# A change to a kernel

A Trainium2 kernel in raw Bass. Each change is traced through the code before it is run; then its result is given, and at the end why.

## The inputs

From the reference program:

~~~python
D_MODEL = 1024
BATCH = 1
SEQ = 256
DEPTH = 1
CHUNK = 64
Q_BLOCK = 128
N_MEM = 256
EPS = 1e-6
SB_HD = 128
SB_HEADS = D_MODEL // SB_HD
SB_W = SB_HEADS * SB_HD
ML_HEADS = 4
ML_HD = D_MODEL // ML_HEADS
ML_W = ML_HEADS * ML_HD
X_HEADS = 4
X_HD = D_MODEL // X_HEADS
X_W = X_HEADS * X_HD
CONV_W = 4
D_FF = 4 * D_MODEL
N_BRANCH = 3
IN_SIZES = (SB_W, SB_W, SB_W, ML_W, ML_W, ML_W, ML_W, ML_HEADS, ML_HEADS, X_W, N_BRANCH * D_MODEL)
IN_SPLITS = tuple(int(v) for v in np.cumsum(IN_SIZES)[:-1])
N_IN = int(sum(IN_SIZES))
HEAD_DIM = 64
N_ATT_HEADS = 12
ATT_WIDTH = N_ATT_HEADS * HEAD_DIM
DILATED_PATTERNS = ((128, 1), (512, 4), (2048, 16))
ATT_BLOCK = 128
SSM_EXPAND = 2
SSM_INNER = SSM_EXPAND * D_MODEL
SSM_HEAD_DIM = 64
SSM_HEADS = SSM_INNER // SSM_HEAD_DIM
SSM_GROUPS = 8
SSM_STATE = 128
SSM_CONV = 4
SSM_CHUNK = 128
CONV_DIM = SSM_INNER + 2 * SSM_GROUPS * SSM_STATE
FFN_HIDDEN = 4 * D_MODEL
N_BRANCHES = 2
IN_PROJ_WIDTH = sum(IN_SPLITS_2)
def setup_inputs(seed=0):
    out = dict(first_inputs(seed))
    for name, value in second_inputs(seed + 1).items():
        if name != "x":
            out[name + "_2"] = value
    return out
def setup_inputs(seed=0):
    import zlib
    import numpy as np
    out = dict(_drawn_inputs(seed))
    spreads = {}
    factors = {'g_mix': 3.634,
     'b_gate': 8.0,
     'conv_b': 64.0,
     'ml_norm_g': 40.872,
     'g_mem': 8.0,
     'q_norm_g': 8.0,
     'k_norm_g': 8.0,
     'g_mlp': 8.453,
     'b_gate_2': 200.0,
     'conv_b_2': 200.0,
     'norm_mix_pre_w_2': 8.0,
     'dt_bias_2': 3.97,
     'd_skip_2': 64.0,
     'ssm_norm_w_2': 64.0,
     'norm_mix_post_w_2': 64.0,
     'norm_ffn_pre_w_2': 64.0,
     'norm_ffn_post_w_2': 64.0,
     'a_log_2': 3.349}
    for name, (base, spread) in spreads.items():
        noise = np.random.default_rng([zlib.crc32(name.encode()), seed]).standard_normal(out[name].shape)
        drawn = base * np.exp(spread * noise) if base else spread * noise
        out[name] = jnp.asarray(drawn.astype(out[name].dtype))
    for name, factor in factors.items():
        out[name] = (out[name] * factor).astype(out[name].dtype)
    return out
~~~

## The kernel

This version passes the check below. Parts that the changes do not touch are left out, as marked.

~~~python
import concourse.bass as bass
from concourse import mybir
from contextlib import ExitStack
FP32 = mybir.dt.float32
FP32R = mybir.dt.float32r
ALU = mybir.AluOpType
ACT = mybir.ActivationFunctionType
AXX = mybir.AxisListType.X
P = 128
T = 256
D = 1024
KT = D // P
CW = 256
EPS = 1e-6
SLOTS = 3
STAGES = (("cross", 12), ("stick", 12), ("mlstm", 16), ("gx", 8), ("gs", 8), ("gm", 8), ("out", 4), ("up", 16),
          ("down", 16), ("att", 9), ("ssm", 24), ("ga", 8), ("gq", 12), ("out2", 4), ("up2", 16), ("down2", 16))
def unit_tables():
# ... lines 19 to 25 stand in the diff
SBQ, SBK, SBV, MLQ, MLK, MLV, MLO, MLI = (n * D for n in range(8))
XQ = MLI + 8
GATE = XQ + D
AQ, AK, AV = 0, 768, 1536
SZ = 2304
# ... lines 31 to 33 left out
SDT = SC + 1024
GATE2 = SDT + 32
H0, M0, Y0 = 0, 8, 16
H2, M2 = M0, H0
YSB, YML, YX = Y0, Y0 + 8, Y0 + 16
YAT, YSS = Y0, Y0 + 6
U0 = 8
SQ = 4400
OPND = 40
TAB = 40 * KT + 20
PARAM_TILES = (
# ... lines 45 to 51 stand in the diff
    col = {}
    for t, tile in enumerate(PARAM_TILES):
        at = 0
        for name, rows in tile:
            col[name] = t * P + at
# ... lines 57 to 65 left out
def build(nc, a, out):
    ctx = ExitStack()
    with ctx:
# ... lines 69 to 71 left out
        def S(name):
            if name not in sems:
                sems[name] = ctx.enter_context(nc.semaphore(name))
            return sems[name]
        raw = sb("raw", [P, SLOTS, KT, CW])
        w_hi = sb("w_hi", [P, SLOTS, KT, CW], FP32R)
        w_lo = sb("w_lo", [P, SLOTS, KT, CW], FP32R)
        x_hi = sb("x_hi", [P, OPND, T], FP32R)
        x_lo = sb("x_lo", [P, OPND, T], FP32R)
        res = sb("res", [P, KT, T])
        mix = sb("mix", [P, KT, T])
# ... lines 83 to 97 left out
        def cells(at, *dims):
            n = 1
            for d in dims:
                n *= d
            v = arena[:, at:at + n]
            if len(dims) == 2:
                return v.rearrange("p (a b) -> p a b", a=dims[0])
            if len(dims) == 3:
                return v.rearrange("p (a b c) -> p a b c", a=dims[0], b=dims[1])
            return v
        def bank(b, *dims):
            v = ps[:, b, :]
            if len(dims) == 3:
                return v[:, 0:dims[0] * dims[1] * dims[2]].rearrange("p (a b c) -> p a b c", a=dims[0], b=dims[1])
            if len(dims) == 2:
                return v[:, 0:dims[0] * dims[1]].rearrange("p (a b) -> p a b", a=dims[0])
            return v[:, 0:dims[0]]
        def pc(name, k=0):
            return pcol[:, col[name] + k:col[name] + k + 1]
        def rows(t, at, n):
            return t[:, at:at + n, :]
        def need(eng, name, n):
            if n > 0:
                eng.wait_ge(S(name), n)
# ... lines 122 to 135 left out
        w_in, w_in2 = a["w_in"][0], a["w_in_2"][0]
        def cols_of(w, k0, nk, at, n=CW):
            return w[k0 * P:(k0 + nk) * P, at:at + n].rearrange("(k p) n -> p k n", p=P)
        def halves(w, k0, at, nk=KT):
            h = nk // 2
            return [(cols_of(w, k0 + n, h, at), n, h, 0, CW) for n in (h, 0)]
        def load(eng, u, parts):
            s = u % SLOTS
            need(eng, f"w_split{s}", u // SLOTS)
            for src, k0, nk, c0, nc_ in parts:
                name = f"w_early{u}_{k0}" if u < 2 else f"w_in{s}"
                eng.dma_start(raw[:, s, k0:k0 + nk, c0:c0 + nc_], src).then_inc(S(name), 16)
        def split_hi(act, u):
            s, n = u % SLOTS, u // SLOTS
            act.wait_ge(S(f"w_in{s}"), n * 32 + (32 if s == 2 else 0))
            need(act, f"unit{s}", n)
            nc.scalar.copy(w_hi[:, s], raw[:, s]).then_inc(S(f"w_hi{s}"), 1)
        def split_lo(dve, u):
            s = u % SLOTS
            dve.wait_ge(S(f"w_hi{s}"), u // SLOTS + 1)
            nc.vector.tensor_tensor(w_lo[:, s], raw[:, s], w_hi[:, s].bitcast(FP32), ALU.subtract)\
                .then_inc(S(f"w_split{s}"), 1)
        def finished(eng, u):
            eng.wait_ge(S(f"unit{u % SLOTS}"), u // SLOTS + 1)
        def evacuated(eng, u):
            eng.wait_ge(S(f"bank{u % SLOTS}"), BANKED[u] + 1)
        def taken(u):
            return S(f"bank{u % SLOTS}")
        def unit_bank(u):
            return bank(u % SLOTS, 2, CW)
        def products(pe, u, o, at, tok, nk=KT, out_=None, start=True, stop=True, lo=None, k0=0):
            s = u % SLOTS
            dst = unit_bank(u)[:, o] if out_ is None else out_
            for k in range(k0, nk):
                if lo is not None:
                    name, before, per = lo
                    pe.wait_ge(S(name), before + k // per + 1)
                for m, (wt, xt) in enumerate(((w_hi, x_hi), (w_hi, x_lo), (w_lo, x_hi))):
                    if tok:
                        l, r = xt[:, at + k, o * P:(o + 1) * P], wt[:, s, k, :]
                    else:
                        l, r = wt[:, s, k, o * P:(o + 1) * P], xt[:, at + k, :]
                    last = nc.tensor.matmul(dst, l, r, start=start and k == 0 and m == 0,
                                            stop=stop and k == nk - 1 and m == 2)
            return last
# ... lines 181 to 189 left out
        g_out, g_arow, g_bsum, g_top, g_one = (cells(5120, 2, T)[0:4], *(cells(n, T)[0:4] for n in (5632, 5888, 6144, 6400)))
        g_lf, g_zf, g_zi = (cells(n, T)[0:4] for n in (6656, 6912, 7168))
        s_q, s_k, s_v, s_e, s_p, s_n, s_ls = (cells(0, 2, T), cells(512, 2, T), cells(1024, 2, T), cells(1536, 2, 384),
                                              cells(2304, 2, 384), cells(3072, 2, 384), cells(3840, 2, 384))
        m_qkp, m_cv, m_v, m_o = cells(4608, 4, 260), cells(5648, 4, T), cells(6672, 2, T), cells(0, 2, T)
# ... lines 195 to 200 stand in the diff
        d_xp, d_cv, d_z = cells(0, 4, 260), cells(1040, 4, T), cells(2064, 2, T)
        d_ab, d_cb, d_xd, d_ec, d_sq, d_r, d_y = (cells(3584, 4, T), cells(4624, 384), cells(5008, 2, T), cells(5520, 4, 384),
                                                  cells(2576, 2, T), cells(3088, T), cells(7056, 2, T))
        y_f, y_g, y_res = cells(0, 2, D), cells(2048, D), cells(4400, 2, D)
        y_sq = [cells(n, 512) for n in (3072, 3584, 6448, 6960)]
# ... lines 206 to 209 left out
        def wide(w):
            return w.rearrange("p k n -> p (k n)").rearrange("p (k n) -> p k n", k=4)
        def y_cols(c):
            return slice(c * 512, (c + 1) * 512)
# ... lines 214 to 225 left out
        def U(stage, i, n=0, per=1):
            return BASE[stage] + per * i + n
        def cross_units(i):
            k, second, third = (U("cross", i, n, 3) for n in range(3))
            return (k, third, second) if i == 0 else (k, second, third)
        block = ctx.enter_context(nc.Block())
        @block.sync
        def _(sp):
# ... lines 234 to 243 stand in the diff
            def deep(stage, w):
                for i in range(16):
                    load(sp, U(stage, i), halves(w, i % 4 * KT, i // 4 * CW))
            quarters(memt, a["mem_t"], "mem_in")
            for i in range(4):
# ... lines 249 to 257 left out
                else:
                    load(sp, k, mem_k)
                    load(sp, q, x_q)
                    load(sp, v, mem_v)
            for i in range(4):
                for n, c in enumerate((SBQ, SBK, SBV)):
                    load(sp, U("stick", i, n, 3), halves(w_in, 0, i * CW + c))
# ... lines 265 to 273 stand in the diff
            for i in range(3):
                for n, c in enumerate((AQ, AK, AV)):
                    load(sp, U("att", i, n, 3), halves(w_in2, 0, i * CW + c))
            for i in range(8):
                load(sp, U("ssm", i, 0, 3), halves(w_in2, 0, i * CW + SX))
# ... lines 279 to 290 left out
            for b in range(16):
                u = U("down2", b)
                sp.wait_ge(S(f"w_split{u % SLOTS}"), u // SLOTS)
                for k in (0, 2):
                    k0 = b % 8 * 4 + k
                    sp.dma_start(wide(raw[:, u % SLOTS])[:, k:k + 2], cols_of(a["w_down_2"][0], k0, 2, b // 8 * 512, 512))\
                        .then_inc(S(f"w_in{u % SLOTS}"), 16)
            for b in range(4):
                t, v = b // 2, y_cols(b % 2)
                sp.wait_ge(S("y_ready"), b + 1)
                sp.dma_start(out[0, t * P:(t + 1) * P, v], y_f[:, t, v]).then_inc(S("y_out"), 16)
            sp.wait_ge(S("y_out"), 64)
        @block.gpsimd
        def _(pool):
            nc.gpsimd.memset(eps, EPS).then_inc(S("eps"), 1)
            nc.gpsimd.memset(ones, 1.0).then_inc(S("ones"), 1)
            pool.wait_ge(S("thin_rows"), 1)
            pool.dma_start(a["rows"][0:2, 0:4].rearrange("r h t -> h r t"), g_out).then_inc(S("thin_out"), 16)
            pool.wait_ge(S("thin_out"), 16)
            pool.wait_ge(S("y_lo"), 8)
            for j in range(4):
# ... lines 312 to 317 stand in the diff
            pool.wait_ge(S("n_lo"), 2 * KT)
            bias(0)
            pool.wait_ge(S("thin_rows"), 2)
            pool.dma_start(a["rows"][2], t_acs).then_inc(S("thin_out"), 16)
            pool.wait_ge(S("thin_out"), 32)
# ... lines 323 to 325 left out
            for j in range(8):
# ... lines 327 to 329 left out
                pool.dma_start(d_ab, a["rows"][2, 4 * j:4 * j + 4, :].partition_broadcast(P)).then_inc(S("rnn_bc"), 16)
            pool.wait_ge(S("r_post"), KT)
            pool.dma_start(y_g, a["norm_ffn_post_w_2"][0].partition_broadcast(P)).then_inc(S("y_g"), 16)
        @block.scalar
        def _(act):
# ... lines 335 to 340 left out
            def tables():
                act.preload_act_table_set("natural_log_exp_and_others")
            def evac(u, dst, func=ACT.Copy):
                finished(act, u)
                A(dst, unit_bank(u), func).then_inc(taken(u), 1)
            def split():
                split_hi(act, next(ahead))
# ... lines 348 to 356 left out
            def early_hi(u):
                next(ahead)
                for n in (0, 4):
                    act.wait_ge(S(f"w_early{u}_{n}"), 16)
                    A(w_hi[:, u, n:n + 4], raw[:, u, n:n + 4], ACT.Copy)\
                        .then_inc(S(f"w_hi{u}_half" if n == 0 else f"w_hi{u}"), 1)
            def x_square(b):
                v = slice(2 * b, 2 * b + 2)
                A(mix[:, v], res[:, v], ACT.Square).then_inc(S("x_sq"), 1)
            def x_normed(b):
                act.wait_ge(S("x_n"), b + 1)
                A(rows(x_hi, H0 + 2 * b, 2), mix[:, 2 * b:2 * b + 2], ACT.Copy).then_inc(S("xn_hi"), 1)
# ... lines 369 to 371 left out
            inv_rms(mem_row, bank(6, T), D).then_inc(S("mem_rs"), 1)
            early_hi(1)
            for b in range(4):
# ... lines 375 to 377 left out
                last.then_inc(S("x_hi"), 1)
# ... lines 379 to 399 left out
            inv_rms(x_row, bank(7, T), D).then_inc(S("x_rs"), 1)
            cross_v(0)
            act.wait_ge(S("tab"), 16)
            A(gate_hi, thin[:, :, 0:36], ACT.Copy).then_inc(S("thin_hi"), 1)
# ... lines 404 to 409 left out
            def cross(i, j):
# ... lines 411 to 430 left out
                A(rows(x_hi, 2 * j + YX, 2), bank(6, 2, T), ACT.Copy).then_inc(S("y_hi"), 1)
                if i < 4:
                    cross_v(i)
                else:
                    evac(U("cross", i, 2, 3), s_v)
                    A(x_hi[:, M0 + 3], cst[:, P:3 * P], ACT.Copy).then_inc(S("sums_r"), 1)
# ... lines 437 to 444 left out
            def stick_high(j):
                act.wait_ge(S("s_nm"), j + 1)
                A(n_hi, s_n, ACT.Copy).then_inc(S("s_nh"), 1)
# ... lines 448 to 450 left out
            def stick_out(j):
                act.wait_ge(S("s_y"), j + 1)
                A(rows(x_hi, 2 * j + YSB, 2), bank(7, 2, T), ACT.Copy).then_inc(S("y_hi"), 1)
# ... lines 454 to 472 left out
            def mlstm_silu(i):
                act.wait_ge(S("rnn_cv"), i + 1)
# ... lines 475 to 479 left out
            def mlstm_norm(j):
                act.wait_ge(S("rnn_ss"), j + 1)
                inv_rms(m_r, bank(6, T), T).then_inc(S("rnn_r"), 1)
            def mlstm_square(j):
                act.wait_ge(S("rnn_hm"), j + 1)
                A(m_sq, m_hm, ACT.Square).then_inc(S("rnn_sq"), 1)
            def mlstm_gate(j):
                evacuated(act, U("mlstm", j, 3, 4))
                A(m_o, m_o, ACT.Sigmoid).then_inc(S("m_o"), 1)
            def mlstm_out(j):
                act.wait_ge(S("rnn_y"), j + 1)
                A(rows(x_hi, 2 * j + YML, 2), m_hm, ACT.Copy).then_inc(S("y_hi"), 1)
# ... lines 492 to 507 left out
            for i in range(1, 4):
# ... lines 509 to 521 left out
                mlstm_out(i - 1)
                evac(U("mlstm", i, 3, 4), m_o)
            def gate(u, k, n, b_gate):
                finished(act, u)
                act.wait_ge(S("p_used"), n + 1)
# ... lines 527 to 555 stand in the diff
                for k in (2 * b, 2 * b + 1):
                    A(x_hi[:, at + k], src[:, k], ACT.Identity, scale=pc(g, k)).then_inc(S(name), 1)
            def inverse(n, power=-0.5):
                act.wait_ge(S("n_ss"), n + 1)
                chain(A(rs_row(), bank(7, T), ACT.Ln, bias=eps, scale=1.0 / D))
# ... lines 561 to 569 left out
            def turned(c):
                if c in (3, 5, 7, 9):
                    g = (c - 3) // 2
                    act.wait_ge(S("r_ct"), g + 1)
                    A(y_res[:, g // 2, y_cols(g % 2)], bank(7, 512), ACT.Copy).then_inc(S("r_turned"), 1)
            def hidden(stage, c0, extra=None, early=0):
                for c in range(16):
# ... lines 577 to 583 left out
                    else:
                        A(f, unit_bank(u), ACT.Relu).then_inc(taken(u), 1)
# ... lines 586 to 590 left out
                    A(rows(x_hi, 2 * c + U0, 2), cells(1024 + 512 * (c % 2), 2, T), ACT.Copy).then_inc(S("f_hi"), 1)
# ... lines 592 to 609 left out
            A(step_hi[:, :, 28:32], thin[:, :, 36:40], ACT.Copy).then_inc(S("thin_hi"), 1)
# ... lines 611 to 622 left out
            def att_turned(j):
                act.wait_ge(S("soft_t"), j + 5)
                A(a_pT, ps[:, 3:7, 0:384], ACT.Copy).then_inc(S("soft_pt"), 1)
            def att_out(j):
                act.wait_ge(S("soft_y"), j + 5)
                A(rows(x_hi, 2 * j + YAT, 2), bank(7, 2, T), ACT.Copy).then_inc(S("y_hi"), 1)
# ... lines 629 to 645 left out
            def ssm_silu(i):
                act.wait_ge(S("rnn_cv"), i + 5)
# ... lines 648 to 672 left out
            def ssm_out(j):
                act.wait_ge(S("rnn_y"), j + 5)
                A(rows(x_hi, 2 * j + YSS, 2), d_y, ACT.Copy).then_inc(S("y_hi"), 1)
# ... lines 676 to 690 left out
            for i in range(1, 8):
# ... lines 692 to 698 left out
                ssm_square(i - 1)
                ssm_z(i)
                tables()
                ssm_decay(i)
                if i == 7:
# ... lines 704 to 723 stand in the diff
                split()
                evacuated(act, U("out2", b))
                squares(mix, 2 * b)
            split()
            act.wait_ge(S("out_half"), 1)
            A(sq[:, 6], mix[:, 6], ACT.Square).then_inc(S("half_sq"), 1)
# ... lines 730 to 732 left out
            for k in range(KT):
                act.wait_ge(S("r_post"), k + 1)
                A(x_hi[:, H0 + k], res[:, k], ACT.Identity, scale=pc("norm_ffn_pre_w_2", k)).then_inc(S("n_hi"), 1)
# ... lines 736 to 759 left out
        def _(dve):
            ahead = iter(range(len(FILLED)))
            chain = Chain(dve, S("dve_chain"))
            V = nc.vector
            tt, ts, stt = V.tensor_tensor, V.tensor_scalar, V.scalar_tensor_tensor
            def split():
                split_lo(dve, next(ahead))
            def evac(u, dst):
                finished(dve, u)
                V.tensor_copy(dst, unit_bank(u)).then_inc(taken(u), 1)
# ... lines 770 to 772 left out
            def low(at, src, hi_name, n, lo_name, k=2):
                dve.wait_ge(S(hi_name), n)
                tt(rows(x_lo, at, k), src, rows(x_hi, at, k).bitcast(FP32), ALU.subtract).then_inc(S(lo_name), 1)
            for n, name in enumerate(("p_used", "q_proj", "deep0", "deep1")):
                V.memset(small[:, 200 + n:201 + n], 0.0).then_inc(S(name), 1)
            def mem_pair(b):
                dve.wait_ge(S("mem_sq"), b + 1)
                v = cells(2048, KT, T)
                tt(v[:, 2 * b], v[:, 2 * b], v[:, 2 * b + 1], ALU.add).then_inc(S("mem_pair"), 1)
            for b in range(4):
                v = slice(2 * b, 2 * b + 2)
                dve.wait_ge(S(f"mem_in{b // 2 * 4}"), 16)
                tt(cells(2048, KT, T)[:, v], memt[:, v], memt[:, v], ALU.mult).then_inc(S("mem_sq"), 1)
# ... lines 786 to 795 left out
            def early_lo(u):
                next(ahead)
                for n in (0, 4):
                    dve.wait_ge(S(f"w_hi{u}_half" if n == 0 else f"w_hi{u}"), 1)
                    tt(w_lo[:, u, n:n + 4], raw[:, u, n:n + 4], w_hi[:, u, n:n + 4].bitcast(FP32), ALU.subtract)\
                        .then_inc(S(f"w_lo{u}_half" if n == 0 else f"w_split{u}"), 1)
            early_lo(0)
            early_lo(1)
            for b in range(4):
                dve.wait_ge(S("x_hi"), b + 1)
# ... lines 806 to 808 left out
                last.then_inc(S("x_lo"), 1)
            def x_pair(b):
                dve.wait_ge(S("x_sq"), b + 1)
                tt(mix[:, 2 * b], mix[:, 2 * b], mix[:, 2 * b + 1], ALU.add).then_inc(S("x_pair"), 1)
# ... lines 813 to 816 left out
            def cross_q(i):
                u = cross_units(i)[1]
                finished(dve, u)
                tt(c_kq[:, 2:4], unit_bank(u), bc(x_row, 2), ALU.mult).then_inc(taken(u), 1)
            def cross_k(i):
# ... lines 822 to 828 left out
                else:
                    tt(c_kq[:, 0:2], unit_bank(u), bc(mem_row, 2), ALU.mult).then_inc(taken(u), 1)
            cross_k(0)
            dve.wait_ge(S("mem_ct"), 1)
            V.tensor_copy(mem_col, bank(5, 2, P)[:, :, 0:1].rearrange("p a b -> p (a b)")).then_inc(S("mem_col"), 1)
# ... lines 834 to 844 left out
            def gate_inputs():
                dve.wait_ge(S("thin_z"), 1)
                ts(g_zi, bank(7, T)[0:4], b_i, None, ALU.add)
                ts(g_zf, bank(7, T)[32:36], b_f, None, ALU.add).then_inc(S("thin_b"), 1)
# ... lines 849 to 862 left out
            def cross(i, j):
# ... lines 864 to 895 left out
                V.tensor_copy(c_pT, bank(5, 2, T)).then_inc(S("soft_pt"), 1)
# ... lines 897 to 904 left out
                if i == 4:
                    dve.wait_ge(S("thin_ct"), 1)
                    V.tensor_copy(acol, bank(7, 2, 4)).then_inc(S("thin_col"), 1)
# ... lines 908 to 951 left out
            def mlstm_pair(j):
                dve.wait_ge(S("rnn_sq"), j + 1)
                tt(m_sq[:, 0], m_sq[:, 0], m_sq[:, 1], ALU.add).then_inc(S("m_pair"), 1)
            def mlstm_conv(i):
# ... lines 956 to 960 left out
                last.then_inc(S("rnn_cv"), 1)
# ... lines 962 to 968 left out
            def mlstm_scores(j):
                dve.wait_ge(S("rnn_s"), j + 1)
                stt(m_sc, bank(3, 384), 1.0 / 16, m_w, ALU.mult, ALU.mult).then_inc(S("rnn_sc"), 1)
            def mlstm_divide(j):
                dve.wait_ge(S("m_den"), j + 1)
                dve.wait_ge(S("rnn_e"), j + 1)
                chain(stt(m_r, bank(4, T), -1.0, m_e, ALU.mult, ALU.max))
                chain(tt(m_r, m_r, bank(4, T), ALU.max))
                chain(V.reciprocal(m_r, m_r))
                dve.wait_ge(S("rnn_num"), j + 1)
                tt(m_hm, bank(5, 2, T), bc(m_r, 2), ALU.mult).then_inc(S("rnn_hm"), 1)
            def mlstm_scale(j):
                dve.wait_ge(S("rnn_r"), j + 1)
                for c in range(2):
                    last = stt(m_hm[:, c], m_hm[:, c], pc("ml_norm_g", 2 * j + c), m_r, ALU.mult, ALU.mult)
                chain(last)
            def mlstm_gate(j):
                dve.wait_ge(S("m_o"), j + 1)
                tt(m_hm, m_hm, m_o, ALU.mult).then_inc(S("rnn_y"), 1)
                low(2 * j + YML, m_hm, "y_hi", j + 9, "y_lo")
            split()
            dve.wait_ge(S("thin_out"), 16)
            V.memset(m_qkp[:, :, 0:3], 0.0).then_inc(S("m_pad"), 1)
# ... lines 992 to 1000 left out
            for i in range(1, 4):
# ... lines 1002 to 1004 left out
                evac(U("mlstm", i, 1, 4), m_qkp[:, 2:4, 3:259])
                split()
                mlstm_divide(i - 1)
                mlstm_conv(i)
# ... lines 1009 to 1015 stand in the diff
                dst = rows(mix, 2 * i, 2)
                evacuated(dve, u - 1)
# ... lines 1018 to 1044 stand in the diff
                    stt(x_lo[:, at + k], src[:, k], pc(g, k), x_hi[:, at + k].bitcast(FP32),
                        ALU.mult, ALU.subtract).then_inc(S(names[1]), 1)
            def pair(n, b):
                sq = cells(SQ, KT, T)
                dve.wait_ge(S("n_sq"), 4 * n + b + 1)
                tt(sq[:, 2 * b], sq[:, 2 * b], sq[:, 2 * b + 1], ALU.add).then_inc(S("n_pair"), 1)
                if n < 3 and b in (1, 2):
# ... lines 1052 to 1065 stand in the diff
                    if g is not None:
                        lower(dst, g, b, 0)
                    pair(n, b)
            def scaled(n, src, b):
                if b == 0:
                    dve.wait_ge(S("n_r"), n + 1)
                v = slice(2 * b, 2 * b + 2)
                tt(cells(2048, KT, T)[:, v], src[:, v], bc(rs_row(), 2), ALU.mult).then_inc(S("n_t"), 1)
            def added(g, b, before):
                dve.wait_ge(S("n_t"), before + b + 1)
# ... lines 1076 to 1082 stand in the diff
                    u = U(stage, c)
                    f, q = cells(512 * (c % 2), 2, T), cells(1024 + 512 * (c % 2), 2, T)
                    evacuated(dve, u)
                    chain(tt(q, f, bc(rs_row(), 2), ALU.mult))
                    tt(q, q, f, ALU.mult).then_inc(S("f_sq"), 1)
# ... lines 1088 to 1119 left out
            def step_sizes():
                dve.wait_ge(S("thin_z"), 2)
                ts(t_z, bank(7, T)[0:32], dtb, None, ALU.add).then_inc(S("thin_b"), 1)
# ... lines 1123 to 1126 left out
                V.tensor_tensor_scan(t_acs, t_one, t_la, 0.0, ALU.mult, ALU.add).then_inc(S("thin_rows"), 1)
            def step_columns():
                dve.wait_ge(S("thin_ct"), 2)
                V.tensor_copy(dtc, dt_columns()[:, 0])
                V.tensor_copy(acs, dt_columns()[:, 1]).then_inc(S("thin_col"), 1)
            def att_logits(j):
                dve.wait_ge(S("a_bias"), 16 * j + 16)
                dve.wait_ge(S("soft_lg"), j + 5)
                stt(a_p, ps[:, 3:7, 0:384], 0.125, a_bias, ALU.mult, ALU.add).then_inc(S("a_b"), 1)
                dve.wait_ge(S("a_b"), j + 1)
                V.tensor_reduce(ax[:, 0:4], a_p[:, :, 0:P], AXX, ALU.max, negate=True)
                V.tensor_reduce(ax[:, 4:8], a_p[:, :, P:384], AXX, ALU.max, negate=True).then_inc(S("soft_mx"), 1)
# ... lines 1139 to 1147 left out
            for n, dst in enumerate((a_q, a_k)):
                u = U("att", 0, n, 3)
                finished(dve, u)
                tt(dst, unit_bank(u), bc(rs_row(), 2), ALU.mult).then_inc(taken(u), 1)
# ... lines 1152 to 1177 left out
            def ssm_skip(j):
                if j:
                    dve.wait_ge(S("y_lo"), j + 15)
# ... lines 1181 to 1189 left out
            def ssm_pair(j):
                dve.wait_ge(S("rnn_sq"), j + 5)
                tt(d_sq[:, 0], d_sq[:, 0], d_sq[:, 1], ALU.add).then_inc(S("d_pair"), 1)
            def ssm_conv(i):
                dve.wait_ge(S("rnn_c0"), i + 5)
                conv(d_xp, d_cv, "_2", ssm_tiles(i), 32).then_inc(S("rnn_cv"), 1)
# ... lines 1196 to 1204 left out
            V.memset(d_xp[:, :, 0:3], 0.0).then_inc(S("m_pad"), 1)
# ... lines 1206 to 1233 left out
                ssm_pair(i - 1)
            ssm_inputs(7)
            split()
            ssm_mask(7)
            split()
# ... lines 1239 to 1252 stand in the diff
                evacuated(dve, U("gq", i, 0, 3))
                finished(dve, U("gq", i, 2, 3))
                tt(gt, gt, ps[:, 3:5, 0:T], ALU.mult).then_inc(S("q_proj"), 1)
                dve.wait_ge(S("q_proj"), i + 2)
# ... lines 1257 to 1263 stand in the diff
            dve.wait_ge(S("n_sq"), 12)
            V.tensor_copy(mix[:, 7], bank(3, T)).then_inc(taken(U("out2", 3)), 1)
            def post_scaled(k):
                tt(nt[:, k], mix[:, k], rs_row(), ALU.mult).then_inc(S("n_t"), 1)
            def post_added(k):
# ... lines 1269 to 1292 left out
            def final_gain(c, t):
# ... lines 1294 to 1296 left out
                tt(y_f[:, t, y_cols(c)], y_bank(c, t), y_g[:, y_cols(c)], ALU.mult).then_inc(S("y_f"), 1)
# ... lines 1298 to 1303 left out
            ts(y_bias, y_ss[:, :, 0], 1.0 / D, EPS, ALU.mult, ALU.add).then_inc(S("y_bias"), 1)
# ... lines 1305 to 1314 left out
        def _(pe):
            FP, TOK = False, True
            def mm(o, l, r, start=True, stop=True):
                return nc.tensor.matmul(o, l, r, start=start, stop=stop)
            def tr(o, i):
                return nc.tensor.transpose(o, i, ident[0:i.shape[0], 0:i.shape[0]])
            def begin(u):
                need(pe, f"bank{u % SLOTS}", BANKED[u])
                pe.wait_ge(S(f"w_split{u % SLOTS}"), u // SLOTS + 1)
            def half(u, o, at, tok=FP, nk=KT, lo=None):
# ... lines 1325 to 1327 left out
                if o == 1:
                    last.then_inc(S(f"unit{u % SLOTS}"), 1)
            def unit(u, at, tok=FP, nk=KT, lo=None):
                half(u, 0, at, tok, nk, lo)
                half(u, 1, at, tok, nk)
            def unit_late(u, at, lo):
                begin(u)
                for k0, nk in ((0, 6), (6, KT)):
                    for o, dst in enumerate((unit_bank(u)[:, 0], bank(5, T))):
                        last = products(pe, u, o, at, FP, nk, out_=dst, stop=nk == KT, lo=lo, k0=k0)
                last.then_inc(S(f"unit{u % SLOTS}"), 1)
            def early(u, o, at, tok, kind, hi, lo):
                dst = bank(3, T) if u == 0 and o else unit_bank(u)[:, o]
                cols = slice(o * P, (o + 1) * P)
                wt, xt = ((w_hi, x_hi), (w_hi, x_lo), (w_lo, x_hi))[kind]
                for k in range(KT):
                    if kind == 1:
                        pe.wait_ge(S(lo), k // 2 + 1)
                    else:
                        name = ("w_hi", None, "w_lo")[kind]
                        if kind == 0:
                            pe.wait_ge(S(hi), k // 2 + 1)
                            pe.wait_ge(S(f"w_hi{u}_half" if k < 4 and u < 2 else f"w_hi{u}"), 1)
                        else:
                            pe.wait_ge(S(f"w_lo{u}_half" if k < 4 and u < 2 else f"w_split{u}"), 1)
# ... lines 1353 to 1369 left out
            last.then_inc(S(f"unit{k}"), 1)
# ... lines 1371 to 1379 left out
            last.then_inc(S(f"unit{v}"), 1)
# ... lines 1381 to 1388 left out
            last.then_inc(S(f"unit{q}"), 1)
            def gate_sums():
                pe.wait_ge(S("tab"), 16)
                pe.wait_ge(S("thin_lo"), 1)
                thin_products(bank(7, T)[0:36], gate_hi, gate_lo, H0).then_inc(S("thin_z"), 1)
# ... lines 1394 to 1475 left out
            def mlstm_scores(j):
                pe.wait_ge(S("rnn_qk"), j + 1)
                for d in range(2):
                    mm(bank(3, 384)[:, 0:T], m_cv[:, 2 + d, 0:P], m_cv[:, d, :], d == 0, d == 1)
                for d in range(2):
                    last = mm(bank(3, 384)[:, T:384], m_cv[:, 2 + d, P:T], m_cv[:, d, P:T], d == 0, d == 1)
                last.then_inc(S("rnn_s"), 1)
# ... lines 1483 to 1503 left out
            for i in range(1, 4):
# ... lines 1505 to 1509 left out
                mlstm_values(i - 1)
                half(v, 1, H0, TOK)
                half(o, 0, H0)
                mlstm_sums(i - 1)
                half(o, 1, H0)
# ... lines 1515 to 1534 stand in the diff
            def norm(n, b):
                pe.wait_ge(S("n_pair"), 4 * n + b + (n < 3))
                last = mm(bank(7, T), ones, cells(SQ, KT, T)[:, 2 * b], n == 3 and b == 0, b == 3)
                if b == 3:
                    last.then_inc(S("n_ss"), 1)
            def deep(stage, done0):
                for b in range(16):
                    u, c = U(stage, b), b // 4
                    begin(u)
                    pe.wait_ge(S("f_lo"), 8 * done0 + 4 * (b % 4 + 1))
                    if b % 4 == 0:
                        pe.wait_ge(S(f"deep{c % 2}"), c // 2 + done0 + 1)
                    for o in range(2):
# ... lines 1548 to 1555 stand in the diff
            norm_folded(0)
            half(U("up", 0), 1, H0)
            norm(0, 3)
            for i in range(1, 16):
                unit(U("up", i), H0)
# ... lines 1561 to 1653 left out
            pe.wait_ge(S("y_lo"), 15)
# ... lines 1655 to 1665 left out
            pe.wait_ge(S("y_lo"), 23)
            for i in range(4):
                unit(U("gq", i, 0, 3), H2)
                pe.wait_ge(S("q_proj"), i + 1)
                for kb in range(2):
# ... lines 1671 to 1674 left out
                    last.then_inc(S(f"unit{u % SLOTS}"), 1)
# ... lines 1676 to 1680 left out
            products(pe, u, 0, M2, FP).then_inc(S("out_6"), 1)
# ... lines 1682 to 1687 left out
            first = [(U("up2", n), o, first_banks(U("up2", n))[o]) for n in range(2) for o in range(2)]
# ... lines 1689 to 1741 left out
def constants():
# ... lines 1743 to 1746 left out
    first = [2.0 ** (-(i + 1)) for i in range(8)]
# ... lines 1748 to 1756 left out
def layouts(given):
# ... lines 1758 to 1761 left out
    for name, at in param_columns().items():
# ... lines 1763 to 1765 left out
    gates, steps = given["w_in"][0][:, MLI:MLI + 8], given["w_in_2"][0][:, SDT:SDT + 32]
# ... lines 1767 to 1776 left out
def kernel(**inputs):
# ... lines 1778 to 1790 left out
    a["rows"] = nc.dram_tensor("rows", (3, 32, T), FP32, kind="Internal").ap()
# ... lines 1792 to 1795 left out
~~~

## The check

Each version is built for the chip and then run in the instruction-level simulator with its race detector on. The run must end, and the outputs must be finite and agree with the reference within bounds. A version can fail by a data race, a semaphore race, a deadlock, NaN or inf, wrong values, a read of memory that it has not written, or a refusal by the build. The simulator fills memory that was never written with NaN and refuses most reads of bytes that still belong to an earlier tile. The race detector takes semaphore waits and drains, with what follows from them, as order. Queue order serves between TensorE's matmuls and transposes, except in the row-tile case below; on another engine it does not order a compute instruction's write after an earlier compute instruction's read, whatever the distance. It also counts as data races, when nothing orders them, two engines on one PSUM bank and 32-partition quadrant, reads included; two matmuls from different row tiles of one tiling mode into one bank and quadrant; and two Pool instructions in which different Q7 cores both read or both write the same 16 partitions, the cores being counted from each operand's start partition. A wait on an engine's compute instruction covers its earlier compute instructions. Most reads of SBUF or PSUM bytes last written under another tensor's name are refused, padding included.

## Change 1, to the kernel above

~~~diff
--- before.py
+++ after.py
@@ -19,7 +19,7 @@
     base, filled = {}, []
     for name, n in STAGES:
         base[name] = len(filled)
-        filled += [not (name.startswith("down") or name == "gq" and k % 3) for k in range(n)]
+        filled += [not (name.startswith("down") or name in ("gx", "gs", "gm") or name == "gq" and k % 3) for k in range(n)]
     before = [sum(filled[v] for v in range(u % SLOTS, u, SLOTS)) for u in range(len(filled))]
     return base, filled, before
 BASE, FILLED, BANKED = unit_tables()
@@ -45,7 +45,7 @@
     (("conv_w_2", 128),),
     (("conv_w", 64), ("conv_b", 16), ("g_mix", 8), ("g_mem", 8), ("g_mlp", 8), ("ml_norm_g", 8),
      ("q_norm_g", 2), ("k_norm_g", 2), ("norm_mix_pre_w_2", 8)),
-    (("b_gate", 24), ("conv_b_2", 32), ("ssm_norm_w_2", 16), ("b_gate_2", 16), ("norm_mix_post_w_2", 8),
+    (("conv_b_2", 32), ("ssm_norm_w_2", 16), ("b_gate_2", 16), ("norm_mix_post_w_2", 8),
      ("norm_ffn_pre_w_2", 8)),
 )
 def param_columns():
@@ -195,6 +195,17 @@
         m_bc, m_w, m_sc, m_e, m_hm, m_sq, m_r = (cells(512, 2, T), cells(1024, 384), cells(1408, 384), cells(1792, T),
                                                  cells(2048, 2, T), cells(2560, 2, T), cells(3072, T))
         gt = cells(3344, 2, T)
+        g_t, g_p, g_bias = cells(3344, 2, 512), cells(0, 2, 512), (cells(4608, 512), cells(5120, 512))
+        mixt = mix.rearrange("p k n -> p (k n)").rearrange("p (t n) -> p t n", t=2)
+        branches = (("gx", YX, 2 * D), ("gs", YSB, 0), ("gm", YML, D))
+        def gate_bank(t):
+            return bank(t, 512)
+        def proj_bank(t):
+            return bank(2 + 5 * t, 512)
+        def turned_bank(b):
+            return bank(3 + b, 2, T)
+        def gate_unit(s, n):
+            return U(branches[s // 2][0], s % 2, n, 4)
         a_q, a_k, a_v, a_bias, a_p, a_pT = (cells(0, 2, T), cells(512, 2, T), cells(6144, 2, T), cells(1536, 4, 384),
                                             cells(3072, 4, 384), cells(4608, 4, 384))
         t_acs, t_dt, t_z, t_la, t_sp, t_one = (mix[0:32, n] for n in range(6))
@@ -234,10 +245,11 @@
             def quarters(dst, src, name):
                 for n in (0, 4):
                     sp.dma_start(dst[:, n:n + 4], src[:, n:n + 4]).then_inc(S(f"{name}{n}"), 16)
-            def gated(stage, w, wp, gate):
-                for i in range(4):
-                    load(sp, U(stage, i, 0, 2), halves(w, 0, i * CW + gate))
-                    load(sp, U(stage, i, 1, 2), halves(wp, 0, i * CW))
+            def wide_load(u, w, k0, at):
+                sp.wait_ge(S(f"w_split{u % SLOTS}"), u // SLOTS)
+                for k in (0, 2):
+                    sp.dma_start(wide(raw[:, u % SLOTS])[:, k:k + 2], cols_of(w, k0 + k, 2, at, 512))\
+                        .then_inc(S(f"w_in{u % SLOTS}"), 16)
             def plain(stage, w, n):
                 for i in range(n):
                     load(sp, U(stage, i), halves(w, 0, i * CW))
@@ -265,9 +277,12 @@
             for i in range(4):
                 for n, c in enumerate((MLQ, MLK, MLV, MLO)):
                     load(sp, U("mlstm", i, n, 4), halves(w_in, 0, i * CW + c))
-            gated("gx", w_in, a["w_x_proj"][0], GATE + 2 * D)
-            gated("gs", w_in, a["w_sb_proj"][0], GATE)
-            gated("gm", w_in, a["w_ml_proj"][0], GATE + D)
+            for s in range(6):
+                wp = a[("w_x_proj", "w_sb_proj", "w_ml_proj")[s // 2]][0]
+                for n in range(2):
+                    wide_load(gate_unit(s, n), w_in, 4 * n, GATE + branches[s // 2][2] + s % 2 * 512)
+                for n in range(2):
+                    wide_load(gate_unit(s, 2 + n), wp, 4 * n, s % 2 * 512)
             plain("out", a["w_out"][0], 4)
             plain("up", a["w_ff1"][0], 16)
             deep("down", a["w_ff2"][0])
@@ -312,6 +327,14 @@
                 need(pool, "rnn_hm", j)
                 pool.dma_start(m_bc, a["rows"][0:2, j:j + 1, :].rearrange("r h t -> (r h) t").partition_broadcast(P))\
                     .then_inc(S("rnn_bc"), 16)
+            for s in range(6):
+                if s < 2:
+                    pool.wait_ge(S("rnn_cv"), 4)
+                else:
+                    pool.wait_ge(S("g_sum"), s - 1)
+                at = branches[s // 2][2] + s % 2 * 512
+                pool.dma_start(g_bias[s % 2], a["b_gate"][0, at:at + 512].partition_broadcast(P))\
+                    .then_inc(S("g_bias"), 16)
             def bias(j):
                 need(pool, "a_b", j)
                 pool.dma_start(a_bias, a["att_bias"][:, 4 * j:4 * j + 4, :]).then_inc(S("a_bias"), 16)
@@ -527,29 +550,41 @@
                 for c in range(2):
                     last = A(gt[:, c], unit_bank(u)[:, c], ACT.Sigmoid, bias=pc(b_gate, k + c))
                 last.then_inc(taken(u), 1)
-            def mixed(i, n, at=M0):
+            def mixed(i, n):
                 act.wait_ge(S("p_used"), n + 2)
-                A(rows(x_hi, 2 * i + at, 2), rows(mix, 2 * i, 2), ACT.Copy).then_inc(S("mix_hi"), 1)
-            def gated(stage, i, k, n, b_gate="b_gate"):
+                A(rows(x_hi, 2 * i + M2, 2), rows(mix, 2 * i, 2), ACT.Copy).then_inc(S("mix_hi"), 1)
+            def gated(stage, i, k, n, b_gate):
                 split()
                 gate(U(stage, i, 0, 2), 2 * i + k, n, b_gate)
                 split()
+            def sigmoid(s):
+                act.wait_ge(S("g_sum"), s + 1)
+                A(g_t, g_t, ACT.Sigmoid).then_inc(S("g_sig"), 1)
+            def turned_high(b):
+                act.wait_ge(S("mix_t"), max(b, 1))
+                A(rows(x_hi, 2 * b + M0, 2), turned_bank(b), ACT.Copy).then_inc(S("mix_hi"), 1)
             mlstm_exps(3)
-            gated("gx", 0, 16, 0)
-            gated("gx", 1, 16, 1)
-            mlstm_square(3)
-            gated("gx", 2, 16, 2)
+            for s in range(6):
+                split()
+                if s == 1:
+                    mlstm_square(3)
+                split()
+                if s == 5:
+                    turned_high(0)
+                    turned_high(1)
+                split()
+                if s == 1:
+                    tables()
+                    mlstm_norm(3)
+                sigmoid(s)
+                if s == 1:
+                    mlstm_gate(3)
+                split()
+                if s == 1:
+                    mlstm_out(3)
             tables()
-            mlstm_norm(3)
-            mlstm_gate(3)
-            mlstm_out(3)
-            gated("gx", 3, 16, 3)
-            for i in range(4):
-                gated("gs", i, 0, 4 + i)
-            for i in range(4):
-                gated("gm", i, 8, 8 + i)
-                mixed(i, 8 + i)
-            tables()
+            turned_high(2)
+            turned_high(3)
             def squares(src, at):
                 A(rows(cells(SQ, KT, T), at, 2), rows(src, at, 2), ACT.Square).then_inc(S("n_sq"), 1)
             def high(src, g, b, at=H0, name="n_hi"):
@@ -704,20 +739,20 @@
                     split()
                 ssm_norm(i - 1)
                 if i == 7:
-                    gate(U("ga", 0, 0, 2), 0, 12, "b_gate_2")
+                    gate(U("ga", 0, 0, 2), 0, 0, "b_gate_2")
                 ssm_out(i - 1)
-            gated("ga", 1, 0, 13, "b_gate_2")
+            gated("ga", 1, 0, 1, "b_gate_2")
             ssm_square(7)
-            gated("ga", 2, 0, 14, "b_gate_2")
+            gated("ga", 2, 0, 2, "b_gate_2")
             tables()
             ssm_norm(7)
             ssm_out(7)
-            gated("ga", 3, 0, 15, "b_gate_2")
+            gated("ga", 3, 0, 3, "b_gate_2")
             for i in range(4):
-                gate(U("gq", i, 0, 3), 2 * i + 8, 16 + i, "b_gate_2")
+                gate(U("gq", i, 0, 3), 2 * i + 8, 4 + i, "b_gate_2")
                 for _ in range(3):
                     split()
-                mixed(i, 16 + i, M2)
+                mixed(i, 4 + i)
             tables()
             sq = cells(SQ, KT, T)
             for b in range(3):
@@ -1009,7 +1044,7 @@
                 mlstm_scale(i - 1)
                 split()
                 mlstm_gate(i - 1)
-            def gated(stage, i, first, n=None, splits=2):
+            def gated(stage, i, splits=2):
                 for _ in range(splits):
                     split()
                 u = U(stage, i, 1, 2)
@@ -1018,27 +1053,61 @@
                 finished(dve, u)
                 tt(gt, gt, unit_bank(u), ALU.mult).then_inc(taken(u), 1)
                 evacuated(dve, u)
-                if first:
-                    V.tensor_copy(dst, gt).then_inc(S("p_used"), 1)
+                V.tensor_copy(dst, gt).then_inc(S("p_used"), 1)
+            def gate_sum(s):
+                dve.wait_ge(S("g_bias"), 16 * s + 16)
+                finished(dve, gate_unit(s, 1))
+                need(dve, "g_mul", 2 * s)
+                for t in range(2):
+                    last = tt(g_t[:, t], gate_bank(t), g_bias[s % 2], ALU.add)
+                last.then_inc(S("g_sum"), 1)
+            def gate_mul(s, t):
+                if t == 0:
+                    dve.wait_ge(S("g_sig"), s + 1)
+                    need(dve, "g_add", 2 * s - 4)
+                if t == 0 and s == 5:
+                    dve.wait_ge(S("g_half"), 1)
                 else:
-                    tt(dst, dst, gt, ALU.add).then_inc(S("p_used"), 1)
-                if n is not None:
-                    low(2 * i + M0, dst, "mix_hi", n, "mix_lo")
+                    finished(dve, gate_unit(s, 3))
+                dst = mixt[:, t, y_cols(s % 2)] if s < 2 else g_p[:, t]
+                tt(dst, g_t[:, t], proj_bank(t), ALU.mult).then_inc(S("g_mul"), 1)
+            def gate_add(s, t):
+                dve.wait_ge(S("g_mul"), 2 * s + t + 1)
+                v = mixt[:, t, y_cols(s % 2)]
+                tt(v, v, g_p[:, t], ALU.add).then_inc(S("g_add"), 1)
+            def turned_low(b):
+                low(2 * b + M0, turned_bank(b), "mix_hi", b + 1, "mix_lo")
             mlstm_weights(3)
-            gated("gx", 0, True)
-            mlstm_scores(3)
-            gated("gx", 1, True)
-            mlstm_divide(3)
-            split()
-            mlstm_pair(3)
-            gated("gx", 2, True, splits=1)
-            mlstm_scale(3)
-            mlstm_gate(3)
-            gated("gx", 3, True)
-            for i in range(4):
-                gated("gs", i, False)
-            for i in range(4):
-                gated("gm", i, False, i + 1)
+            for s in range(6):
+                split()
+                if s == 1:
+                    mlstm_pair(3)
+                split()
+                gate_sum(s)
+                if s == 0:
+                    mlstm_scores(3)
+                if s == 5:
+                    turned_low(0)
+                    turned_low(1)
+                split()
+                if s == 1:
+                    mlstm_scale(3)
+                    mlstm_gate(3)
+                split()
+                if s < 5:
+                    for t in range(2):
+                        gate_mul(s, t)
+                    if s > 1:
+                        for t in range(2):
+                            gate_add(s, t)
+                else:
+                    for t in range(2):
+                        gate_mul(s, t)
+                        gate_add(s, t)
+                if s == 0:
+                    mlstm_divide(3)
+            turned_low(2)
+            turned_low(3)
             def lower(src, g, b, splits, at=H0, names=("n_hi", "n_lo")):
                 for k in (2 * b, 2 * b + 1):
                     dve.wait_ge(S(names[0]), KT * splits + k + 1)
@@ -1052,14 +1121,14 @@
                     dve.wait_ge(S("n_pair"), 4 * n + b + 1)
                     need(dve, "n_fold", 2 * n + b - 1)
                     tt(sq[:, 0], sq[:, 0], sq[:, 2 * b], ALU.add).then_inc(S("n_fold"), 1)
-            def four(stage, dst, add, n, g=None, blocks=4):
+            def four(stage, dst, add, n, second, g=None, blocks=4):
                 for b in range(blocks):
                     u = U(stage, b)
                     if b < 3:
                         split()
                     finished(dve, u)
                     d = dst[:, 2 * b:2 * b + 2]
-                    halves_of = ((d, unit_bank(u)),) if b else ((d[:, 0], unit_bank(u)[:, 0]), (d[:, 1], bank(5, T)))
+                    halves_of = ((d, unit_bank(u)),) if b else ((d[:, 0], unit_bank(u)[:, 0]), (d[:, 1], second))
                     for v, o in halves_of:
                         last = tt(v, v, o, ALU.add) if add else V.tensor_copy(v, o)
                     last.then_inc(taken(u), 1)
@@ -1076,7 +1145,7 @@
                 for k in (2 * b, 2 * b + 1):
                     last = stt(res[:, k], cells(2048, KT, T)[:, k], pc(g, k), res[:, k], ALU.mult, ALU.add)
                 return last
-            four("out", res, True, 0, "g_mlp")
+            four("out", res, True, 0, bank(0, T), "g_mlp")
             split()
             def hidden(stage, c0, early=0):
                 for c in range(16):
@@ -1239,14 +1308,14 @@
             ssm_scale(6)
             ssm_low(6)
             ssm_skip(7)
-            gated("ga", 0, True, splits=0)
-            gated("ga", 1, True)
+            gated("ga", 0, splits=0)
+            gated("ga", 1)
             ssm_gate(7)
             ssm_pair(7)
-            gated("ga", 2, True)
+            gated("ga", 2)
             ssm_scale(7)
             ssm_low(7)
-            gated("ga", 3, True)
+            gated("ga", 3)
             for i in range(4):
                 for _ in range(3):
                     split()
@@ -1257,7 +1326,7 @@
                 dst = rows(mix, 2 * i, 2)
                 tt(dst, dst, gt, ALU.add).then_inc(S("p_used"), 1)
                 low(2 * i + M2, dst, "mix_hi", i + 5, "mix_lo")
-            four("out2", mix, False, 2, blocks=3)
+            four("out2", mix, False, 2, bank(5, T), blocks=3)
             dve.wait_ge(S("out_6"), 1)
             V.tensor_copy(mix[:, 6], unit_bank(U("out2", 3))[:, 0]).then_inc(S("out_half"), 1)
             split()
@@ -1515,20 +1584,56 @@
             def gated(stage, i, at, nk=KT, h=H0):
                 unit(U(stage, i, 0, 2), h)
                 unit(U(stage, i, 1, 2), at, FP, nk)
-            pe.wait_ge(S("y_lo"), 4)
-            gated("gx", 0, YX)
+            def wide_unit(u, at, dst, first):
+                begin(u)
+                for t in range(2):
+                    for k in range(4):
+                        for m, (wt, xt) in enumerate(((w_hi, x_hi), (w_hi, x_lo), (w_lo, x_hi))):
+                            last = nc.tensor.matmul(dst(t), xt[:, at + k, t * P:(t + 1) * P],
+                                                    wide(wt[:, u % SLOTS])[:, k], start=first and k == 0 and m == 0,
+                                                    stop=not first and k == 3 and m == 2)
+                    if t == 0 and u == gate_unit(5, 3):
+                        last.then_inc(S("g_half"), 1)
+                last.then_inc(S(f"unit{u % SLOTS}"), 1)
+            def gates(s):
+                if s == 0:
+                    evacuated(pe, U("mlstm", 3, 1, 4))
+                    evacuated(pe, U("mlstm", 3, 3, 4))
+                else:
+                    pe.wait_ge(S("g_sum"), s)
+                for n in range(2):
+                    wide_unit(gate_unit(s, n), H0 + 4 * n, gate_bank, n == 0)
+                    if n == 0 and s == 5:
+                        turn(0, (0, 1))
+            def projections(s):
+                pe.wait_ge(S("y_lo"), (8, 8, 8, 8, 12, 12)[s])
+                if s == 0:
+                    evacuated(pe, U("mlstm", 3, 2, 4))
+                else:
+                    pe.wait_ge(S("g_mul"), 2 * s)
+                for n in range(2):
+                    wide_unit(gate_unit(s, 2 + n), branches[s // 2][1] + 4 * n, proj_bank, n == 0)
+            def turn(h, tokens):
+                for t in tokens:
+                    pe.wait_ge(S("g_add"), 5 + 2 * h + t)
+                    for k in range(4):
+                        last = tr(turned_bank(2 * h + k // 2)[:, k % 2, t * P:(t + 1) * P],
+                                  mixt[:, t, (4 * h + k) * P:(4 * h + k + 1) * P])
+                        if t == 1 and k in ((3,), (1, 3))[h]:
+                            last.then_inc(S("mix_t"), 1)
+            gates(0)
             mlstm_scores(3)
-            gated("gx", 1, YX)
+            projections(0)
             mlstm_values(3)
-            gated("gx", 2, YX)
+            gates(1)
             mlstm_sums(3)
-            gated("gx", 3, YX)
-            pe.wait_ge(S("y_lo"), 8)
-            for i in range(4):
-                gated("gs", i, YSB)
-            pe.wait_ge(S("y_lo"), 12)
-            for i in range(4):
-                gated("gm", i, YML)
+            projections(1)
+            for s in range(2, 6):
+                gates(s)
+                projections(s)
+            def gated(stage, i, at, nk=KT, h=H0):
+                unit(U(stage, i, 0, 2), h)
+                unit(U(stage, i, 1, 2), at, FP, nk)
             def norm_folded(n):
                 pe.wait_ge(S("n_fold"), 2 * n + 2)
                 mm(bank(7, T), ones, cells(SQ, KT, T)[:, 0], True, False)
@@ -1548,8 +1653,22 @@
                         last = products(pe, u, o, U0 + KT * (b % 4), FP, out_=bank(3 + c % 2 * 2 + o, T),
                                         start=b % 4 == 0, stop=b % 4 == 3)
                     last.then_inc(S(f"unit{u % SLOTS}"), 1)
-            unit_late(U("out", 0), M0, ("mix_lo", 0, 2))
-            unit(U("out", 1), M0)
+            u, v = U("out", 0), U("out", 1)
+            outs = (unit_bank(u)[:, 0], bank(0, T))
+            late = ("mix_lo", 0, 2)
+            turn(1, (0,))
+            begin(u)
+            pe.wait_ge(S("g_sum"), 6)
+            products(pe, u, 0, M0, FP, 4, out_=outs[0], stop=False, lo=late)
+            turn(1, (1,))
+            products(pe, u, 1, M0, FP, 4, out_=outs[1], stop=False)
+            begin(v)
+            products(pe, v, 0, M0, FP, 4, stop=False)
+            products(pe, u, 0, M0, FP, out_=outs[0], lo=late, k0=4)
+            products(pe, u, 1, M0, FP, out_=outs[1], k0=4).then_inc(S(f"unit{u % SLOTS}"), 1)
+            products(pe, v, 0, M0, FP, k0=4)
+            products(pe, v, 1, M0, FP).then_inc(S(f"unit{v % SLOTS}"), 1)
+            evacuated(pe, u)
             unit(U("out", 2), M0)
             unit(U("out", 3), M0)
             half(U("up", 0), 0, H0, lo=("n_lo", 0, 1))
~~~

### Trace

1. Hunks in order.
 - `filled` now excludes gx, gs and gm, which changes BANKED.
 - PARAM_TILES drops b_gate.
 - New arena views: g_t 3344..4368, g_p 0..1024, g_bias 4608..5120 and 5120..5632, and mixt over mix. New bank helpers: gates 0 and 1, projections 2 and 7, turned 3 to 6.
 - sync: `wide_load` replaces `gated` for units 40 to 63.
 - gpsimd: six g_bias DMAs.
 - scalar: `sigmoid`, `turned_high`, and renumbered p_used for ga and gq.
 - vector: `gate_sum`, `gate_mul`, `gate_add`, `turned_low`, and `four` with `second`.
 - tensor: `wide_unit`, `gates`, `projections`, `turn`, and a new start of "out".

2. Unit numbers. cross is 0..11, stick 12..23, mlstm 24..39, gx 40..47, gs 48..55, gm 56..63, out 64..67. `gate_unit(0,0)` is 40 and `gate_unit(5,3)` is 63. Does w_in still add up? `wide_load` issues two DMAs of 16, so 32 per unit, and `split_hi` waits `n * 32`, plus 32 in slot 2. It waits `w_split` at u // 3 first, so only one unit per slot is in flight. Splits: 6 × 4 = 24 on both scalar and vector, the old total (vector 2+2+1+1+2 in gx, then 8 and 8). Counts hold.

3. First use of banks 0, 1, 2 and 7. `gates(0)` waits for units 37 (bank 1) and 39 (bank 0) to be evacuated; `projections(0)` waits for 38 (bank 2). Bank 7 was last read, in printed lines, by `stick_out`. `y_lo` 8 follows each of those reads through y_hi. Later mlstm work in print uses banks 3 to 6. No collision is visible.

4. Reuse of banks. `gates(s)` waits `g_sum` ≥ s, which `gate_sum(s-1)` posts after reading both banks. `projections(s)` waits `g_mul` ≥ 2s, so both products of s-1 have read banks 2 and 7. At s = 5, `g_half` is posted after the t = 0 matmuls of unit 63. The vector engine then reads bank 2 while bank 7 is written: different banks, clean. `start` is set only on k 0, m 0 of the first unit, and each token half has its own bank, so no `first_mm` clears another open group.

5. Could g_p overwrite live m_o (0..512) or m_bc (512..1024)? The first write is `gate_mul(2,0)`. m_o was last read in vector's `mlstm_gate(3)`, whose `low` waits y_hi 12, which scalar posts after rnn_y. That wait orders the read before the write. m_bc fed the weights and exponents; the m_e written by scalar is covered by the rnn_e wait. The body of `mlstm_weights` is left out, but its output passes through scores, tensor products and rnn_num before `mlstm_divide(3)`. No fault shows.

6. mixt and g_p hazards. `gate_add(s,t)` waits `g_mul` 2s+t+1; at (5,0) that is 11, which is its own product. `gate_mul(s,0)` needs `g_add` 2s-4: 0 at s = 2, 6 at s = 5, so the previous reads of g_p are complete. `gate_sum` needs `g_mul` 2s before rewriting g_t. All ordered by semaphores.

7. Turns. `turn(0)` waits g_add 5 and 6, the two adds of s = 4, features 0 to 511; `gate_add(5)` writes features 512 on. `mix_t` rises once for h = 0 and at k 1 and 3 for h = 1; `turned_high` waits 1, 1, 2, 3. Bank 5 is complete for both tokens at mix_t 2, while k 2 and 3 go to bank 6. `turned_low(b)` waits mix_hi b+1, so scalar and vector never share a bank.

8. "out". Unit 64 uses bank 1 and bank 0, after `g_sum` 6. Unit 65 uses bank 2 after `turn(1, (0,))` waited g_add 7, which follows the read by `gate_mul(5,0)`. Unit 66 reuses bank 0 only after `evacuated(pe, u)`, which vector posts after both adds from `((d[:, 0], unit_bank(u)[:, 0]), (d[:, 1], second))`. Unit 65's second half starts only when its first is complete. Bank 7 is free for norms by g_add 8.

9. Deadlock? At s = 1 vector stops in `mlstm_gate(3)` for y_hi 12. Scalar must first run one more split, `split()` before `mlstm_out(3)`. That split needs a unit three earlier, already split by vector and computable by tensor, since `projections(1)` waits only y_lo 8 and g_mul 2. Scalar's `mlstm_norm(3)` needs `mlstm_sums(3)`, behind `gates(1)`, whose weights come from earlier splits. At s = 5 scalar's turned_high(0) needs only unit 60 and the adds of s = 4. No cycle.

10. Renumbering. p_used starts at 1 from the memset; four ga units bring 5; gq unit 0 waits 4+1 = 5 and `mixed` waits 6. mix_hi is 4 after the turns and `low` waits i+5. They agree. b_gate offset 16 × 128 = 2D matches gx. The declaration of `a["b_gate"]` lies in left-out lines.

11. g_bias bytes. m_qkp covers 4608..5648 and its last reader is the conv of i = 3, posting rnn_cv 4, which Pool waits on. For s = 2 Pool waits g_sum 1, the reader of slot 0. Memory reuse is ordered.

12. g_bias counts. For s = 0 and s = 1 Pool runs the same `pool.wait_ge(S("rnn_cv"), 4)`, so both DMAs are issued back to back and both do `.then_inc(S("g_bias"), 16)`. Vector's `gate_sum(0)` waits `16 * s + 16` = 16. What makes that 16 the first DMA's? Nothing between the two issues waits for g_bias. The Trainium skill's DMA page states that two DMAs in flight sharing one semaphore let the later one's engine completions fill the earlier one's count, and that the same queue does not order them; it asks for one semaphore per in-flight slot.

13. The same at s = 2: it is issued after g_sum 1, which needs only g_bias 16, so DMAs 1 and 2 can both be open at the wait for 32. Printed streams elsewhere avoid this: `w_early{u}_{k0}` has one name per half, `thin_out` is waited between issues, and m_bc needs rnn_hm. Here the wait can be met by different increments, so `g_bias[0]` may also be read before it lands.

14. Weighing. Banks, arena reuse, counts and queue progress close on printed lines. The one open place is the shared g_bias semaphore with two Pool DMAs in flight and a wait for the first alone; it exists on every schedule as an ambiguous wait. The forecast is a semaphore race at `dve.wait_ge(S("g_bias"), 16 * s + 16)` for s = 0. The remaining doubt is whether the detector treats two DMAs of one queue as ordered.

Verdict before the run: it fails with a semaphore race (chance of passing: 33 in 100).

### Result

The version failed with a semaphore race.

~~~text
SemaphoreRace: DVE (I-2729) waits for semaphore $124 g_bias >= 16, which can be met by Pool (I-645) (incremented it to 16) and also by Pool (I-647) (incremented it to 32): on hardware the wait may pass after either.
~~~

## Trying a fix

Step 12 found this fault. Pool I-645 and I-647 are the back-to-back `g_bias` DMAs for s = 0 and 1; DVE I-2729 is `gate_sum(0)`, waiting for 16. Step 13's later overlap is the same slip. Giving each buffer its own semaphore mends both.

~~~diff
--- before.py
+++ after.py
@@ -335,5 +335,5 @@
                 at = branches[s // 2][2] + s % 2 * 512
                 pool.dma_start(g_bias[s % 2], a["b_gate"][0, at:at + 512].partition_broadcast(P))\
-                    .then_inc(S("g_bias"), 16)
+                    .then_inc(S(f"g_bias{s % 2}"), 16)
             def bias(j):
                 need(pool, "a_b", j)
@@ -1056,5 +1056,5 @@
                 V.tensor_copy(dst, gt).then_inc(S("p_used"), 1)
             def gate_sum(s):
-                dve.wait_ge(S("g_bias"), 16 * s + 16)
+                dve.wait_ge(S(f"g_bias{s % 2}"), 16 * (s // 2) + 16)
                 finished(dve, gate_unit(s, 1))
                 need(dve, "g_mul", 2 * s)
~~~

Each slot's semaphore now reaches 16, 32 and 48 from its own three DMAs. The DMA for s is issued after `g_sum` reaches s - 1, so after `gate_sum(s-2)` has waited for the slot's previous count and read it. One more semaphore is allocated. The main doubt is a second fault hidden by the first, in left-out mlstm lines or in the new bank and arena reuse; the printed waits look closed, so passing is likely. Chance of passing: 80 in 100.

The patched version passed the check.

The run confirms that one semaphore per buffer removes the race; the patched version was not run on a chip. The patch cures the fault and gives up nothing of the change: the DMAs for s = 0 and 1 can still be in flight together. The forecast's "issued after `g_sum` reaches s - 1" holds from s = 2 on; the first two wait for `rnn_cv`. The printed lines show no other place to mend.

## Why change 1 failed

The deciding rule is that, where a wait counts a DMA, an increment which the wait did not count is safe only when it is ordered after the wait, or after the increments that the wait counted. The second DMA's increment was ordered after neither. The Trainium skill's DMA page gives the ground: up to 16 engines post their own increments, so a shared count does not prove which transfer has landed.

Before the change the gate bias came through `bias=pc(b_gate, k + c)` from the parameter tiles, so there were no DMAs on `g_bias`. By the skill page a chip is exposed too: `gate_sum(0)` could read bias bytes that have not landed. The failing version was not run on a chip.

The trace in hindsight. The forecast of the trace was right, and step 12 decided it. Step 13 carries it on to the wait for 32 with the second and third DMAs, which the message does not report; there the buffer at risk is `g_bias[1]`, which `gate_sum(1)` reads, while `g_bias[0]` is at risk at the first wait. The patched version's split by `s % 2` covers both. Step 13's contrast with `w_early{u}_{k0}` and `thin_out` agrees with the printed lines. The doubt about two DMAs of one queue counting as ordered is settled for this wait: the checker does not take the increments of these two so. Steps 3 and 5 rested partly on left-out lines, and step 10 left the declaration of `a["b_gate"]` open; the patched version keeps those lines and passed.

To carry over. Where a change puts several DMAs on one semaphore, check for each wait whether a DMA that it does not count can already be in flight. If one can, and it is not ordered after the counted increments, the wait does not show that the counted DMAs have landed. Give each in-flight buffer its own semaphore, wait for the total of all that can be in flight, or issue the later DMA only after that wait or after the counted increments.
